# A change to a kernel

A Trainium2 kernel in raw Bass. Each change is traced through the code before it is run; then its result is given, and at the end why.

## The inputs

From the reference program:

~~~python
D_MODEL = 1024
BATCH = 1
SEQ = 2048
DEPTH = 1
DN_HEADS = 4
DN_HEAD_DIM = 128
DN_WIDTH = DN_HEADS * DN_HEAD_DIM
DN_CONV = 5
DN_CHUNK = 64
N_DIR = 2
SWA_Q_HEADS = 8
SWA_KV_HEADS = 2
SWA_HEAD_DIM = 64
SWA_WIDTH = SWA_Q_HEADS * SWA_HEAD_DIM
SWA_KV_WIDTH = SWA_KV_HEADS * SWA_HEAD_DIM
WINDOW = 128
BLOCK = 128
ROPE_THETA = 10000.0
EPS = 1e-6
MIX_WIDTH = DN_WIDTH + SWA_WIDTH
SPLITS = (DN_WIDTH, DN_WIDTH, DN_WIDTH, DN_WIDTH, N_DIR * DN_HEADS, N_DIR * DN_HEADS,
          SWA_WIDTH, SWA_KV_WIDTH, SWA_KV_WIDTH, SWA_WIDTH)
IN_WIDTH = 4 * DN_WIDTH + 2 * N_DIR * DN_HEADS + 2 * SWA_WIDTH + 2 * SWA_KV_WIDTH
CHUNK = 64
N_LEFT_CHUNKS = 8
BAND = (N_LEFT_CHUNKS + 1) * CHUNK
ATT_HEADS = 8
ATT_HEAD_DIM = 64
D_ATT = ATT_HEADS * ATT_HEAD_DIM
D_CONV = D_MODEL // 2
CONV_WIDTH = 3
MAX_REL = 128
N_REL = 2 * MAX_REL + 1
NEG_BIG = -1e30
IN_SIZES = (D_ATT, D_ATT, D_ATT, D_ATT, D_CONV, D_CONV, D_CONV, D_CONV, D_MODEL, D_MODEL)
IN_COLS = sum(IN_SIZES)
def setup_inputs(seed=0):
    out = dict(first_inputs(seed))
    for name, value in second_inputs(seed + 1).items():
        if name != "x":
            out[name + "_2"] = value
    return out
def setup_inputs(seed=0):
    import zlib
    import numpy as np
    out = dict(_drawn_inputs(seed))
    spreads = {}
    factors = {'norm_w': 3.812,
     'dn_out_norm_w': 19.309,
     'swa_q_norm_w': 8.0,
     'swa_k_norm_w': 8.0,
     'swa_sinks': 8.0,
     'rel_bias_2': 64.0,
     'conv_b_2': 64.0,
     'norm_g_2': 8.0,
     'w_att_out_2': 5.694}
    for name, (base, spread) in spreads.items():
        noise = np.random.default_rng([zlib.crc32(name.encode()), seed]).standard_normal(out[name].shape)
        drawn = base * np.exp(spread * noise) if base else spread * noise
        out[name] = __import__('jax').numpy.asarray(drawn.astype(out[name].dtype))
    for name, factor in factors.items():
        out[name] = (out[name] * factor).astype(out[name].dtype)
    return out
~~~

## The kernel

This version passes the check below. Parts that the changes do not touch are left out, as marked.

~~~python
from contextlib import ExitStack
import numpy as np
import concourse.bass as bass
from concourse import mybir
F32 = mybir.dt.float32
F32R = mybir.dt.float32r
I32 = mybir.dt.int32
ALU = mybir.AluOpType
ACT = mybir.ActivationFunctionType
AX_X = mybir.AxisListType.X
P = 128
SEQ = 2048
TILES = SEQ // P
DM = 1024
KT = DM // P
EPS = 1e-6
NCOL = 512
GROUPS = SEQ // NCOL
DN_HEADS = 4
DN_W = DN_HEADS * P
DN_TAPS = 5
DN_TILES = 3 * DN_W // P
GATES = 8
ROW_COLS = 784
ROW_GROUP = ROW_COLS // 2
BETA_AT = 0
SWQ_AT = 16
SWV_AT = SWQ_AT + 640
SW_HEADS = 8
HD = 64
C_ID, C_TRIF, C_TRIB, C_ONES, C_MINF, C_MINB, C_MAXF, C_MAXB = range(8)
# ... lines 32 to 37 stand in the diff
        self.nc, self.name, self.stack, self.used = nc, name, ExitStack(), []
    def __enter__(self):
        self.stack.__enter__()
        return self
    def __exit__(self, *e):
        r = self.stack.__exit__(*e)
        if e[0] is None:
            self.nc.clear_and_free_semaphores(self.used)
            self.nc.all_engine_barrier()
        return r
    def sb(self, name, shape, dt=F32):
        return self.stack.enter_context(self.nc.sbuf_tensor(f"{self.name}_{name}", shape, dt))
    def ps(self, name, shape):
        return self.stack.enter_context(self.nc.psum_tensor(f"{self.name}_{name}", shape, F32))
    def sem(self, name):
        self.used.append(self.nc.alloc_semaphore(f"{self.name}_{name}"))
        engines = (self.nc.gpsimd, self.nc.scalar, self.nc.vector, self.nc.tensor, self.nc.sync)
        engines[len(self.used) % len(engines)].sem_inc(self.used[-1], START)
        return self.used[-1]
    def sems(self, name, n):
        return [self.sem(f"{name}{i}") for i in range(n)]
def split_products(nc, out, parts, first=True, last=True):
    n = len(parts)
    for i, (ah, al, bh, bl) in enumerate(parts):
        nc.tensor.matmul(out, ah, bh, start=(first and i == 0), stop=False)
        nc.tensor.matmul(out, ah, bl, start=False, stop=False)
        mm = nc.tensor.matmul(out, al, bh, start=False, stop=(last and i == n - 1))
    return mm
def of_pair(j, t):
    return 2 * j + t, t % 2, j + t // 2
def tile_pairs(eng, step, peel=1):
# ... lines 69 to 75 left out
def norm_transpose(nc, name, x, norm_row, consts, hi, lo):
    with Ctx(nc, name) as c:
        S = range(4)
# ... lines 79 to 96 left out
        N = TILES // 4
        def pairs(eng, step, first=lambda: None):
# ... lines 99 to 107 left out
        def _(sp):
            for s in S:
                sp.dma_start(xb[s][:], x[s]).then_inc(x_in[s], 16)
                if s == 1:
                    sp.dma_start(wrow[:], norm_row.to_broadcast([P, DM])).then_inc(w_in, 16)
# ... lines 113 to 119 left out
        def _(act):
            def roots(j, p):
                q = p % 2
                for e, (s, u, at) in enumerate(slots(j, p)):
                    act.wait_ge(x_in[s], 16 * u + 16 + START)
                    act.wait_ge(turned[s], u + START)
                    nc.scalar.activation(xs[s][:], xb[s][:], ACT.Square,
                                         accum_out=stat[q][:, 0, e:e + 1]).then_inc(sumsq[q], 1)
                act.wait_ge(var_ready[q], j + p // 2 + 1 + START)
                nc.scalar.activation(stat[q][:, 2, :], stat[q][:, 1, :], ACT.Sqrt).then_inc(rms_ready[q], 1)
            def step(j, p, more):
                if more:
                    roots(j, p + 1)
                for s, u, at in slots(j, p):
                    act.wait_ge(turned[s], u + 1 + START)
                    nc.scalar.copy(hi[:, :, bass.ds(at, P)], pt[s][:].rearrange("p (k t) -> p k t", k=KT)).then_inc(
# ... lines 136 to 138 left out
        def _(dve):
            def norms(j, p):
# ... lines 141 to 143 left out
                nc.vector.tensor_scalar(stat[q][:, 1, :], stat[q][:, 0, :], 1.0 / DM, EPS, ALU.mult,
                                        ALU.add).then_inc(var_ready[q], 1)
# ... lines 146 to 151 left out
            def step(j, p, more):
                if more:
                    norms(j, p + 1)
                for s, u, at in slots(j, p):
                    dve.wait_ge(hi_ready[s], u + 1 + START)
                    nc.vector.tensor_tensor(lo[:, :, bass.ds(at, P)], pt[s][:].rearrange("p (k t) -> p k t", k=KT),
                                            hi[:, :, bass.ds(at, P)].bitcast(F32), ALU.subtract).then_inc(
# ... lines 159 to 162 left out
        def _(pe):
            pe.wait_ge(const_in, 16 + START)
            with pe.Fori(0, N) as j:
                for s in S:
                    pe.wait_ge(xs_ready[s], j + 1 + START)
                    pe.wait_ge(lo_ready[s], j + START)
                    for k in range(KT):
                        at = slice(k * P, (k + 1) * P)
# ... lines 171 to 177 left out
def feature_tile(nc, out, whi, wlo, hi, lo):
    for g in range(GROUPS):
        at = slice(g * NCOL, (g + 1) * NCOL)
        mm = split_products(nc, out[:, at], [(whi[:, k, :], wlo[:, k, :], hi[:, k, at], lo[:, k, at])
                                             for k in range(KT)])
    return mm
def project_conv(nc, w_tiles, conv_w, hi, lo, out):
    PAD = DN_TAPS // 2
    with Ctx(nc, "pc") as c:
# ... lines 187 to 201 left out
        N = DN_TILES // 2
# ... lines 203 to 239 left out
        def _(dve):
# ... lines 241 to 244 left out
            def step(j, more):
                for s in range(2):
# ... lines 247 to 250 left out
                    for t in range(1, DN_TAPS):
                        dve.wait_ge(tap_done[s], j * DN_TAPS + t + START)
                        nc.vector.scalar_tensor_tensor(
                            out=acc[s][:], in0=pre[s][:, t:t + SEQ], scalar=taps[s][:, t:t + 1],
                            in1=acc[s][:], op0=ALU.mult, op1=ALU.add).then_inc(tap_done[s], 1)
# ... lines 256 to 273 left out
def project_rows(nc, name, w_groups, n_groups, width, hi, lo, out, func=ACT.Copy):
    with Ctx(nc, name) as c:
# ... lines 276 to 278 left out
        ob = [c.sb(f"ob{s}", [P, width]) for s in range(2)]
# ... lines 280 to 288 left out
        pieces = [slice(a * KT // 4, (a + 1) * KT // 4) for a in range(4)]
        @block.sync
        def _(sp):
            def store(g, t):
                sp.wait_ge(copied[t % 2], g * H + t // 2 + 1 + START)
                sp.dma_start(out[t, :, bass.ds(g * width, width)], ob[t % 2][:]).then_inc(stored[t % 2], 16)
# ... lines 295 to 310 left out
        def _(act):
            with act.Fori(0, n_groups) as g:
# ... lines 313 to 317 left out
                for t in range(TILES):
# ... lines 319 to 321 left out
                    nc.scalar.activation(ob[s][:], pp[s][:, 0:width], func).then_inc(copied[s], 1)
# ... lines 323 to 330 left out
        def _(pe):
            with pe.Fori(0, n_groups) as g:
                for t in range(TILES):
                    s = t % 2
                    at = slice(t * P, (t + 1) * P)
# ... lines 336 to 343 left out
def delta_prepare(nc, consts, qkv, pack):
    W = DN_W
    with Ctx(nc, "dp") as c:
# ... lines 347 to 376 left out
        def load(sp, j, t):
            sp.dma_start(fm[t % 2][:], qkv[:, :, bass.ds(j * (2 * P) + t * P, P)].rearrange(
# ... lines 379 to 461 left out
        def _(dve):
            def front(j, t, front_waits=True):
# ... lines 464 to 467 left out
                nc.vector.reduce_sum(norm[:, 3, :], sq[:].rearrange("p (m t) -> p m t", m=8), AX_X).then_inc(
                    summed, 1)
                dve.wait_ge(summed, i + 1 + START)
                nc.vector.tensor_scalar(norm[:, 0, :], norm[:, 3, :], EPS, None, ALU.add).then_inc(eps_added, 1)
# ... lines 472 to 481 left out
                for part, frm in ((0, 4), (1, 0)):
                    ins = nc.vector.tensor_tensor(
                        out[s][:, part, :].rearrange("p (h t) -> p h t", h=4),
                        qk[s][:, frm * P:(frm + 4) * P].rearrange("p (h t) -> p h t", h=4),
                        norm[:, 2, frm:frm + 4].unsqueeze(2).to_broadcast([P, 4, P]), ALU.mult)
                ins.then_inc(normed[s], 1)
# ... lines 488 to 493 left out
def delta_gates(nc, consts, rows, dt_bias, a_log, gates):
    N = TILES * GATES
    with Ctx(nc, "dg") as c:
        logits = c.sb("logits", [P, TILES, 2 * GATES])
        tri = c.sb("tri", [P, 3, P])
        bias = c.sb("bias", [P, GATES])
# ... lines 500 to 502 left out
        neg = c.sb("neg", [P, TILES, GATES])
# ... lines 504 to 521 left out
        def _(sp):
# ... lines 523 to 527 left out
            sp.dma_start(bias[:], dt_bias.to_broadcast([P, GATES])).then_inc(loaded, 16)
            sp.dma_start(alog[:], a_log.to_broadcast([P, GATES])).then_inc(loaded, 16)
# ... lines 530 to 536 left out
        def _(act):
            act.wait_ge(loaded, 80 + START)
            nc.scalar.activation(beta[:], logits[:, :, 0:GATES], ACT.Sigmoid).then_inc(act_step, 1)
            nc.scalar.activation(rate[:], alog[:], ACT.Exp).then_inc(act_step, 1)
            act.wait_ge(dve_step, 3 + START)
            nc.scalar.activation(e[:], low[:], ACT.Exp).then_inc(act_step, 1)
# ... lines 543 to 546 left out
            nc.scalar.activation(ecum[:], cum[:], ACT.Exp).then_inc(act_step, 1)
            for d in range(2):
                nc.scalar.activation(pk[:, d, :, G_EREST, :], rest[:, :, 4 * d:4 * d + 4], ACT.Exp)
                act_ins = nc.scalar.activation(
                    pk[:, d, :, G_ETOT, :],
                    sums[:, 1, 0:N].rearrange("p (t g) -> p t g", g=GATES)[:, :, 4 * d:4 * d + 4], ACT.Exp)
# ... lines 553 to 556 left out
        def _(dve):
            bc = [P, TILES, GATES]
            dve.wait_ge(loaded, 80 + START)
            nc.vector.tensor_tensor(x[:], logits[:, :, GATES:2 * GATES], bias[:].unsqueeze(1).to_broadcast(bc),
                                    ALU.add).then_inc(dve_step, 1)
            dve.wait_ge(dve_step, 1 + START)
            nc.vector.tensor_scalar(neg[:], x[:], -1.0, None, ALU.mult).then_inc(dve_step, 1)
            dve.wait_ge(dve_step, 2 + START)
            nc.vector.tensor_tensor(low[:], x[:], neg[:], ALU.min).then_inc(dve_step, 1)
            dve.wait_ge(act_step, 3 + START)
            nc.vector.tensor_scalar(e[:], e[:], 1.0, None, ALU.add).then_inc(dve_step, 1)
            dve.wait_ge(act_step, 4 + START)
            nc.vector.scalar_tensor_tensor(out=soft[:], in0=x[:], scalar=0.0, in1=ln[:], op0=ALU.max,
                                           op1=ALU.add).then_inc(dve_step, 1)
            dve.wait_ge(dve_step, 5 + START)
            nc.vector.tensor_tensor(g[:], soft[:], rate[:].unsqueeze(1).to_broadcast(bc), ALU.mult).then_inc(
# ... lines 573 to 581 left out
            for d in range(2):
                at = slice(4 * d, 4 * d + 4)
# ... lines 584 to 591 left out
        def _(pe):
            pe.wait_ge(dve_step, 7 + START)
            cums = sums[:, 0, 0:N].rearrange("p (t g) -> p t g", g=GATES)
            for d in range(2):
                at = slice(4 * d, 4 * d + 4)
# ... lines 597 to 599 left out
def delta_scan(nc, consts, level_masks, pack, gates, o):
    W = DN_W
    NL = len(LEVELS) - 1
    last = TILES - 1
    with Ctx(nc, "ds") as c:
# ... lines 605 to 609 left out
        D = range(2)
# ... lines 611 to 626 left out
        ob = [c.sb(f"ob{d}", [P, W]) for d in D]
# ... lines 628 to 656 left out
        waited = c.sem("waited")
# ... lines 658 to 665 left out
        def _(sp):
# ... lines 667 to 670 left out
            def step(i, more):
# ... lines 672 to 677 left out
                for d in D:
                    sp.wait_ge(o_copied[d], i + 1 + START)
                    sp.dma_start(o[d, tile_of(d, i)], ob[d][:]).then_inc(stored[d], 16)
# ... lines 681 to 695 left out
        def _(pool):
            def gate(i, d, dst, part, kind):
                nc.gpsimd.tensor_tensor(dst[:], heads(pk[d][:, part, :]),
                                        gt[d][:, kind, :].unsqueeze(2).to_broadcast([P, 4, P]),
# ... lines 700 to 705 left out
            def chunk(i, more):
# ... lines 707 to 713 left out
                for d in D:
                    pool.wait_ge(gated[d], 4 * i + 4 + START)
                    pool.wait_ge(state_done[d], i + START)
                    pool.sem_inc(pool_waited, 1)
# ... lines 718 to 727 left out
        def _(dve):
            dve.wait_ge(const_in, 80 + START)
            id4 = ident[:].unsqueeze(1).to_broadcast([P, 4, P])
# ... lines 731 to 736 left out
            def row_operand(i, d):
                dve.wait_ge(pack_in[d], 32 * i + 32 + START)
                dve.wait_ge(row_done[d], i + START)
                nc.vector.tensor_tensor(tri_g[d][:], tri[:, d, :].unsqueeze(1).to_broadcast([P, 4, P]),
                                        gt[d][:, G_G, :].unsqueeze(2).to_broadcast([P, 4, P]),
                                        ALU.mult).then_inc(row_rhs[d], 1)
            def differences(i, d):
                dve.wait_ge(row_done[d], i + 1 + START)
                dve.wait_ge(a_t_done[d], i + START)
                for h in range(4):
                    at = slice(h * P, (h + 1) * P)
# ... lines 748 to 750 left out
                    ins = nc.vector.scalar_tensor_tensor(out=dec[d][:, 1, h, :], in0=ps[d][:, 3, at],
                                                         scalar=gt[d][:, G_CUM, h:h + 1], in1=valid[:, d, :],
                                                         op0=ALU.subtract, op1=ALU.min)
                ins.then_inc(diff_done[d], 1)
            def first_level(i, d):
                dve.wait_ge(decay_done[d], 2 * i + 2 + START)
                for h in range(4):
                    ins = nc.vector.scalar_tensor_tensor(out=neg_m[d][:, h, :], in0=pk[d][:, 3, h * P:(h + 1) * P],
                                                         scalar=gt[d][:, G_NBETA, h:h + 1],
                                                         in1=dec[d][:, 0, h, :], op0=ALU.mult, op1=ALU.mult)
                ins.then_inc(m_done[d], 1)
                dve.wait_ge(m_done[d], i + 1 + START)
                dve.sem_inc(waited, 1)
                nc.vector.copy_predicated(t1[d][:], masks[:, (1 - d) * len(LEVELS), :].unsqueeze(1).to_broadcast(
                    [P, 4, P]), neg_m[d][:]).then_inc(t1_done[d], 1)
            def chunk(i, more):
                for n in range(NL):
                    for d in D:
                        dve.wait_ge(y_done[d], i * NL + n + 1 + START)
                        dve.sem_inc(waited, 1)
                        nc.vector.copy_predicated(
                            z[d][:, n], masks[:, d * len(LEVELS) + n + 1, :].unsqueeze(1).to_broadcast([P, 4, P]),
# ... lines 773 to 782 left out
                for d in D:
# ... lines 784 to 787 left out
                    for h in range(4):
                        ins = nc.vector.scalar_tensor_tensor(out=state[d][:, h, :], in0=state[d][:, h, :],
                                                             scalar=etot[d][:, h:h + 1],
                                                             in1=ps[d][:, 1, h * P:(h + 1) * P],
                                                             op0=ALU.mult, op1=ALU.add)
                    ins.then_inc(state_done[d], 1)
# ... lines 794 to 803 left out
        def _(act):
            def decays(i, d):
                act.wait_ge(diff_done[d], i + 1 + START)
                nc.scalar.activation(dec[d][:, 0], dec[d][:, 0], ACT.Exp, scale=-1.0).then_inc(decay_done[d], 1)
                nc.scalar.activation(dec[d][:, 1], dec[d][:, 1], ACT.Exp).then_inc(decay_done[d], 1)
            def chunk(i, more):
# ... lines 810 to 827 left out
                for d in D:
                    act.wait_ge(o_done[d], i + 1 + START)
                    act.wait_ge(stored[d], 16 * i + START)
                    nc.scalar.copy(ob[d][:], ps[d][:, 3, :]).then_inc(o_copied[d], 1)
# ... lines 832 to 837 left out
        def _(pe):
            pe.wait_ge(const_in, 80 + START)
            pe.wait_ge(preset, 2 * (2 + NL) + START)
            cols = [slice(h * P, (h + 1) * P) for h in range(4)]
# ... lines 842 to 912 left out
def rope_rows(nc, consts, rows, norm_row, cos, sin, out):
    NH = 10
    W = NH * HD
    with Ctx(nc, "rr") as c:
        ident = c.sb("ident", [P, P])
        wrow = c.sb("wrow", [P, NH, HD])
        S = range(2)
        x = [c.sb(f"x{s}", [P, NH, HD]) for s in S]
        cs = [c.sb(f"cs{s}", [P, 2, HD]) for s in S]
        sq = [c.sb(f"sq{s}", [P, NH, HD]) for s in S]
        st = [c.sb(f"st{s}", [P, 4, NH]) for s in S]
        xn = [c.sb(f"xn{s}", [P, NH, HD]) for s in S]
        xw = [c.sb(f"xw{s}", [P, NH, HD]) for s in S]
        xc = [c.sb(f"xc{s}", [P, NH, HD]) for s in S]
        xr = [c.sb(f"xr{s}", [P, NH, HD]) for s in S]
# ... lines 928 to 944 left out
        def _(sp):
# ... lines 946 to 954 left out
            sp.dma_start(wrow[:], norm_row.to_broadcast([P, W]).rearrange("p (h d) -> p h d", h=NH)).then_inc(
# ... lines 956 to 963 left out
        def _(pool):
# ... lines 965 to 969 left out
            def step(j, t, follow):
# ... lines 971 to 976 left out
                for a, b in ((0, 32), (32, 0)):
                    nc.gpsimd.tensor_tensor(xr[s][:, :, a:a + 32], xw[s][:, :, b:b + 32],
                                            cs[s][:, 1, a:a + 32].unsqueeze(1).to_broadcast([P, NH, 32]),
# ... lines 980 to 983 left out
        def _(dve):
            def sums(j, t):
                i, s, u = of_pair(j, t)
                dve.wait_ge(m["squared"][s], u + 1 + START)
                nc.vector.reduce_sum(st[s][:, 0, :], sq[s][:], AX_X).then_inc(m["summed"][s], 1)
                dve.wait_ge(m["summed"][s], u + 1 + START)
                nc.vector.tensor_scalar(st[s][:, 1, :], st[s][:, 0, :], 1.0 / HD, EPS, ALU.mult,
                                        ALU.add).then_inc(m["eps_added"][s], 1)
            def norm(j, t):
# ... lines 993 to 996 left out
                nc.vector.tensor_tensor(xn[s][:], x[s][:], st[s][:, 3, :].unsqueeze(2).to_broadcast([P, NH, HD]),
# ... lines 998 to 1003 left out
                nc.vector.tensor_tensor(xc[s][:], xw[s][:], cs[s][:, 0, :].unsqueeze(1).to_broadcast([P, NH, HD]),
                                        ALU.mult).then_inc(m["cosed"][s], 1)
            def rotate(j, t):
# ... lines 1007 to 1010 left out
                nc.vector.tensor_tensor(y[s][:, 0:4, :].rearrange("p a (g d) -> p g a d", g=2),
                                        xc[s][:, 0:8, :].rearrange("p (g a) d -> p g a d", g=2),
                                        xr[s][:, 0:8, :].rearrange("p (g a) d -> p g a d", g=2), ALU.add)
                nc.vector.tensor_tensor(y[s][:, 4, :].rearrange("p (g d) -> p g d", g=2), xc[s][:, 8:10, :],
                                        xr[s][:, 8:10, :], ALU.add).then_inc(m["rotated"][s], 1)
# ... lines 1016 to 1034 left out
                act.wait_ge(m["stored"][s], 16 * u + START)
                nc.scalar.copy(yt[s][:].rearrange("p a t -> p (a t)"), pt[s][:, 0:5 * P]).then_inc(m["copied"][s], 1)
                act.wait_ge(m["copied"][s], u + 1 + START)
                act.dma_start(out[i], yt[s][:]).then_inc(m["stored"][s], 16)
            root(0, 0)
            tile_pairs(act, step)
        @block.tensor
        def _(pe):
            pe.wait_ge(const_in, 32 + START)
            with pe.Fori(0, H) as j:
                for s in S:
                    pe.wait_ge(m["rotated"][s], j + 1 + START)
                    pe.wait_ge(m["copied"][s], j + START)
                    for a in range(5):
                        mm = nc.tensor.transpose(pt[s][:, a * P:(a + 1) * P], y[s][:, a, :], ident[:])
                    mm.then_inc(m["turned"][s], 1)
def attention(nc, name, consts, load_tile, n_kt, bias_of, bias_shape, load_bias, sink_rows, head_at, shapes, span, out,
              ahead_load=None):
    nq, nk_tiles, vw = shapes
    first, end, ahead = span
    scale = float(HD) ** -0.5
    S = range(2)
    with Ctx(nc, name) as c:
        ident = c.sb("ident", [P, P])
        bias = c.sb("bias", bias_shape)
        sink = c.sb("sink", [P, 2, 8])
        qr = c.sb("qr", [P, nq, SEQ])
        kr = c.sb("kr", [P, nk_tiles, SEQ])
        vr = c.sb("vr", [P, TILES, vw])
# ... lines 1064 to 1070 stand in the diff
        den = [c.sb(f"den{s}", [P, 4, 8]) for s in S]
        ob = [c.sb(f"ob{s}", [P, 8, HD]) for s in S]
        bank = 512 if n_kt * P <= 512 else 1024
        s_ps = [c.ps(f"s{s}", [P, bank]) for s in S]
        t_ps = c.ps("t", [P, 1024])
        o_ps = [c.ps(f"o{half}", [P, 4, P]) for half in S]
        const_in = c.sem("const_in")
        tile_in = c.sem("tile_in")
        ahead_in = c.sem("ahead_in")
        sink_neg = c.sem("sink_neg")
        pool_waited = c.sem("pool_waited")
# ... lines 1082 to 1090 stand in the diff
        weighed = c.sem("weighed")
        sink_diff = c.sems("sink_diff", 2)
        sink_exp = c.sems("sink_exp", 2)
        den_sum = c.sems("den_sum", 2)
        den_inv = c.sems("den_inv", 2)
        normed = c.sems("normed", 2)
        half_done = c.sems("half_done", 2)
        stored = c.sems("stored", 2)
        block = c.stack.enter_context(nc.Block())
        sinks = sink_rows is not None
        n_const = 2 + 2 * sinks
        LD = load_tile.n_dma
        def wait(eng, sem, count):
            if not (isinstance(count, int) and count <= 0):
                eng.wait_ge(sem, count + START)
        def fixed(t):
            lo = max(0, t + ahead + 1 - n_kt)
            n = min(TILES, t + ahead + 1) - lo
            return t, t // 2, t % 2, lo, n, (n_kt - (t + ahead + 1 - lo)) * P
        def in_loop(j, t):
            return 2 * j + t, j + t // 2, t % 2, 2 * j + (t + ahead + 1 - n_kt), n_kt, 0
        def program(eng, tile, flush=None):
            for t in range(first):
                tile(fixed(t - 1) if t else None, fixed(t), fixed(t + 1))
            with eng.Fori(0, (end - first) // 2) as j:
                for t in (first, first + 1):
                    tile(in_loop(j, t - 1), in_loop(j, t), in_loop(j, t + 1))
            for t in range(end, TILES):
                tile(fixed(t - 1), fixed(t), fixed(t + 1) if t + 1 < TILES else None)
            if flush:
                flush(fixed(TILES - 1))
        def lagged(before, now, h, lag):
            return (now, h - lag) if h >= lag else (before, h - lag + 8)
        @block.sync
        def _(sp):
            load_tile(sp, 0, qr, kr, vr, tile_in)
            sp.dma_start(ident[:], consts[:, C_ID * P:(C_ID + 1) * P]).then_inc(const_in, 16)
            load_bias(sp, bias).then_inc(const_in, 16)
            if sinks:
                for a in range(2):
                    sp.dma_start(sink[:, a, :], sink_rows.to_broadcast([P, 8])).then_inc(const_in, 16)
            with sp.Fori(1, TILES) as t:
                sp.wait_ge(tile_in, t * (LD * 16) + START)
                load_tile(sp, t, qr, kr, vr, tile_in)
            if ahead_load:
                sp.dma_start(ahead_load[0], ahead_load[1]).then_inc(ahead_in, 16)
                sp.wait_ge(ahead_in, 16 + START)
            for s in S:
                sp.wait_ge(stored[s], 16 * TILES // 2 + START)
        def tile_loaded(eng, t):
            if isinstance(t, int):
                eng.wait_ge(tile_in, LD * 16 * min(TILES, t + ahead + 1) + START)
            else:
                eng.wait_ge(tile_in, t * (LD * 16) + LD * 16 * (ahead + 1) + START)
        @block.gpsimd
        def _(pool):
            def tile(before, now, after):
                t, u, s, lo, n, b0 = now
# ... lines 1149 to 1155 stand in the diff
        def _(pe):
            pe.wait_ge(const_in, 16 * n_const + START)
            def scores(now, h):
                t, u, s, lo, n, b0 = now
                N = 8 * t + h
# ... lines 1161 to 1167 stand in the diff
                    w = min(512, n * P - a)
                    mm = nc.tensor.matmul(s_ps[h % 2][:, a:a + w], q[s][rows, qi, :], k[s][rows, ki, a:a + w],
                                          start=True, stop=True)
                mm.then_inc(scored, 1)
            def turn(now, h):
                t, u, s, lo, n, b0 = now
                N = 8 * t + h
                pe.wait_ge(exp_done, N + 1 + START)
                wait(pe, pt_copied, N)
                for a in range(n):
                    mm = nc.tensor.transpose(t_ps[:, a * P:(a + 1) * P], pr[h % 2][:, a * P:(a + 1) * P], ident[:])
                mm.then_inc(turned, 1)
            def values(now, h):
                t, u, s, lo, n, b0 = now
                N = 8 * t + h
# ... lines 1183 to 1192 stand in the diff
                    scores(now, h)
                    for lag, work in ((2, turn), (3, values)):
                        which, hh = lagged(before, now, h, lag)
                        if which:
                            work(which, hh)
            def flush(last):
                turn(last, 6)
                values(last, 5)
                turn(last, 7)
                values(last, 6)
                values(last, 7)
            program(pe, tile, flush)
        @block.vector
        def _(dve):
            def stage_k(now, a):
                t, u, s, lo, n, b0 = now
                if a == 0:
                    tile_loaded(dve, t)
                nc.vector.tensor_copy(k[s][:, a, 0:n * P], kr[:, a, bass.ds(lo * P, n * P)]).then_inc(k_staged[s], 1)
            def denominators(now):
                t, u, s, lo, n, b0 = now
                dve.wait_ge(exp_done, 8 * t + 8 + START)
                if sinks:
                    dve.wait_ge(sink_exp[s], u + 1 + START)
                    nc.vector.tensor_tensor(den[s][:, 0, :], den[s][:, 0, :], den[s][:, 2, :], ALU.add).then_inc(
                        den_sum[s], 1)
                    dve.wait_ge(den_sum[s], u + 1 + START)
                nc.vector.reciprocal(den[s][:, 3, :], den[s][:, 0, :]).then_inc(den_inv[s], 1)
                dve.wait_ge(den_inv[s], u + 1 + START)
            def finish(now, half):
                t, u, s, lo, n, b0 = now
# ... lines 1224 to 1243 stand in the diff
                for h in range(8):
# ... lines 1245 to 1260 stand in the diff
                        denominators(before)
                        finish(before, 0)
                    if h == 4 and before:
                        finish(before, 1)
                    if after and 4 <= h < 4 + nk_tiles:
                        stage_k(after, h - 4)
            def flush(last):
                if sinks:
                    sink_minus_max(last)
                denominators(last)
                finish(last, 0)
                finish(last, 1)
            dve.wait_ge(const_in, 16 * n_const + START)
            if sinks:
                nc.vector.tensor_scalar(sink[:, 1, :], sink[:, 1, :], -1.0, None, ALU.mult).then_inc(sink_neg, 1)
                dve.wait_ge(sink_neg, 1 + START)
            for a in range(nk_tiles):
                stage_k(fixed(0), a)
            program(dve, tile, flush)
# ... lines 1280 to 1295 stand in the diff
                act.wait_ge(turned, N + 1 + START)
                wait(act, weighed, N - 1)
                nc.scalar.copy(prt[h % 2][:, 0:n * P], t_ps[:, 0:n * P]).then_inc(pt_copied, 1)
            def sink_exponent(now):
                t, u, s, lo, n, b0 = now
                act.wait_ge(sink_diff[s], u + 1 + START)
                nc.scalar.activation(den[s][:, 2, :], den[s][:, 1, :], ACT.Exp).then_inc(sink_exp[s], 1)
            def store(now):
                t, u, s, lo, n, b0 = now
                act.wait_ge(normed[s], u + 1 + START)
                act.dma_start(out[t].rearrange("p (h d) -> p h d", h=8), ob[s][:]).then_inc(stored[s], 16)
            def tile(before, now, after):
                for h in range(8):
                    which, hh = lagged(before, now, h, 2)
                    if which:
                        copy_turned(which, hh)
                    exponent(now, h)
                    if h == 1 and sinks and before:
                        sink_exponent(before)
                    if h == 6 and before:
                        store(before)
            def flush(last):
                copy_turned(last, 6)
                copy_turned(last, 7)
                if sinks:
                    sink_exponent(last)
                store(last)
            program(act, tile, flush)
def mix_output(nc, consts, delta_o, norm_row, sw_o, gate_rows, raw, x, out):
    W = DN_W
    with Ctx(nc, "mo") as c:
        S = range(2)
# ... lines 1328 to 1358 left out
        def _(sp):
# ... lines 1360 to 1368 left out
            sp.dma_start(wrow[:], norm_row.to_broadcast([P, P])).then_inc(const_in, 16)
# ... lines 1370 to 1377 left out
        def _(pool):
            with pool.Fori(0, H) as j:
                for s in S:
                    pool.wait_ge(m["rows_in"][s], 64 * j + 64 + START)
                    nc.gpsimd.tensor_tensor(of[s][:, 0, :], of[s][:, 0, :], of[s][:, 1, :], ALU.add).then_inc(
# ... lines 1383 to 1387 left out
        def _(dve):
            def rows(j, t):
# ... lines 1390 to 1392 left out
                nc.vector.reduce_sum(st[s][:, 0, :], of[s][:, 1, :].rearrange("p (h d) -> p h d", h=4), AX_X).then_inc(
                    m["summed"][s], 1)
                dve.wait_ge(m["summed"][s], u + 1 + START)
                nc.vector.tensor_scalar(st[s][:, 1, :], st[s][:, 0, :], 1.0 / P, EPS, ALU.mult, ALU.add).then_inc(
# ... lines 1397 to 1400 left out
                nc.vector.tensor_tensor(mix[s][:, 0:W].rearrange("p (h d) -> p h d", h=4),
                                        of[s][:, 0, :].rearrange("p (h d) -> p h d", h=4),
                                        st[s][:, 3, :].unsqueeze(2).to_broadcast(h4), ALU.mult).then_inc(
# ... lines 1404 to 1406 left out
                nc.vector.tensor_tensor(mv, mv, wrow[:].unsqueeze(1).to_broadcast(h4), ALU.mult).then_inc(
# ... lines 1408 to 1416 left out
            def step(j, t, follow):
# ... lines 1418 to 1424 left out
                nc.vector.tensor_tensor(xin[s][:], pp[s][:], xin[s][:], ALU.add).then_inc(m["added"][s], 1)
            for a in range(4):
                at = slice(a * KT // 4, (a + 1) * KT // 4)
# ... lines 1428 to 1436 left out
        def _(act):
# ... lines 1438 to 1453 left out
            for a in range(4):
                at = slice(a * KT // 4, (a + 1) * KT // 4)
# ... lines 1456 to 1486 left out
def project_features(nc, name, w_tiles, n_tiles, hi, lo, out, func):
    with Ctx(nc, name) as c:
        raw, whi, wlo = weight_tiles(c)
        S = range(2)
        ob = [c.sb(f"ob{s}", [P, SEQ]) for s in S]
# ... lines 1492 to 1499 left out
        N = n_tiles // 2
        @block.sync
        def _(sp):
            def step(j, more):
# ... lines 1504 to 1507 left out
                for s in S:
                    sp.wait_ge(copied[s], j + 1 + START)
                    sp.dma_start(out[2 * j + s], ob[s][:]).then_inc(stored[s], 16)
# ... lines 1511 to 1518 left out
        def _(act):
# ... lines 1520 to 1522 left out
            def step(j, more):
                for s in S:
# ... lines 1525 to 1528 left out
                    nc.scalar.activation(ob[s][:], pp[s][:], func).then_inc(copied[s], 1)
# ... lines 1530 to 1548 left out
def project_gated_conv(nc, w_tiles, conv_w, hi, lo, out):
    PAD = 2
    with Ctx(nc, "gc") as c:
        raw, whi, wlo = weight_tiles(c)
        S = range(2)
# ... lines 1554 to 1573 left out
        N = 4
# ... lines 1575 to 1618 left out
        def _(dve):
# ... lines 1620 to 1628 left out
            def step(i, more):
# ... lines 1630 to 1636 left out
                nc.vector.tensor_scalar(acc[:], gu[:, 0:SEQ], cw[:, bass.ds(i, 1), 0].rearrange("p a -> p a"),
                                        cw[:, bass.ds(i, 1), 3].rearrange("p a -> p a"), ALU.mult,
                                        ALU.add).then_inc(conv_done, 1)
                for t in (1, 2):
                    dve.wait_ge(conv_done, 3 * i + t + START)
                    nc.vector.scalar_tensor_tensor(out=acc[:], in0=gu[:, t:t + SEQ], scalar=cw[:, bass.ds(i, 1), t],
                                                   in1=acc[:], op0=ALU.mult, op1=ALU.add).then_inc(conv_done, 1)
# ... lines 1644 to 1667 left out
def merge_branches(nc, consts, att_o, z_rows, yconv, w_att, w_conv, sig, out):
    K4 = 4
    with Ctx(nc, "mb") as c:
        S = range(2)
# ... lines 1672 to 1716 left out
        with ExitStack() as first:
# ... lines 1718 to 1749 left out
            def _(act):
                for k in range(K4):
                    act.dma_start(cr[k], yconv[k]).then_inc(c_in[k], 16)
                for half in range(2):
                    with act.Fori(half * H // 2, (half + 1) * H // 2) as j:
                        for s in S:
                            act.wait_ge(turned[s], j + 1 + START)
                            nc.scalar.copy(ahi[:, :, bass.ds(j * (2 * P) + s * P, P)],
                                           pt[s][:].rearrange("p (k t) -> p k t", k=K4)).then_inc(a_hi[s], 1)
                    for k in (2 * half, 2 * half + 1):
# ... lines 1760 to 1763 left out
            def _(dve):
                for half in range(2):
                    with dve.Fori(half * H // 2, (half + 1) * H // 2) as j:
                        for s in S:
                            at = bass.ds(j * (2 * P) + s * P, P)
# ... lines 1769 to 1771 left out
                    for k in (2 * half, 2 * half + 1):
# ... lines 1773 to 1800 left out
        def _(pe):
            def emit(i, s):
                pe.wait_ge(w_lo, i + 1 + START)
                for out_ps, h, l, k0, done, free in ((pa, ahi, alo, 0, prod_a, a_done), (pc, chi, clo, K4, prod_c, c_done)):
                    pe.wait_ge(free, i + START)
                    for g in range(GROUPS):
                        at = slice(g * NCOL, (g + 1) * NCOL)
# ... lines 1808 to 1820 left out
        def _(dve):
            def step(i, s, more):
# ... lines 1823 to 1832 left out
                nc.vector.tensor_tensor(yb[:], ya[:], yb[:], ALU.add).then_inc(m_done, 1)
# ... lines 1834 to 1838 left out
def final_output(nc, m_fm, w_out, x, norm_row, out):
    with Ctx(nc, "fo") as c:
        S = range(2)
# ... lines 1842 to 1861 left out
        def load_m(sp, j, t):
            i, s, u = of_pair(j, t)
            sp.dma_start(mt[s][:], m_fm[:, :, bass.ds(j * (2 * P) + t * P, P)].rearrange("k p t -> p k t")).then_inc(
# ... lines 1865 to 1869 left out
        def _(sp):
# ... lines 1871 to 1883 left out
            for a in range(4):
                at = slice(a * KT // 4, (a + 1) * KT // 4)
                sp.dma_start(raw[:, at, :], w_out[:, at, :]).then_inc(w_in[a], 16)
            load_m(sp, 0, 1)
            sp.dma_start(wrow[:], norm_row.to_broadcast([P, DM])).then_inc(const_in, 16)
# ... lines 1889 to 1894 left out
        def _(act):
# ... lines 1896 to 1900 left out
            def step(j, t, follow):
# ... lines 1902 to 1906 left out
                nc.scalar.activation(y[s][:], total[s][:], ACT.Square, accum_out=st[s][:, 0:1]).then_inc(
# ... lines 1908 to 1911 left out
            for a in range(4):
                at = slice(a * KT // 4, (a + 1) * KT // 4)
# ... lines 1914 to 1917 left out
        def _(dve):
# ... lines 1919 to 1923 left out
            def step(j, t, follow):
# ... lines 1925 to 1929 left out
                nc.vector.tensor_tensor(total[s][:], pp[s][:], xin[s][:], ALU.add).then_inc(m["added"][s], 1)
                dve.wait_ge(m["squared"][s], u + 1 + START)
                nc.vector.tensor_scalar(st[s][:, 1:2], st[s][:, 0:1], 1.0 / DM, EPS, ALU.mult,
                                        ALU.add).then_inc(m["eps_added"][s], 1)
# ... lines 1934 to 1939 left out
            for a in range(4):
                at = slice(a * KT // 4, (a + 1) * KT // 4)
# ... lines 1942 to 1960 left out
def build(nc, d, out, scratch, stage=lambda name: True):
# ... lines 1962 to 1969 left out
    if stage("dense1"):
        with nc.sbuf_tensor("h_hi", [P, KT, SEQ], F32R) as hi, nc.sbuf_tensor("h_lo", [P, KT, SEQ], F32R) as lo:
# ... lines 1972 to 1995 left out
    if stage("dense2"):
        with nc.sbuf_tensor("h2_hi", [P, KT, SEQ], F32R) as hi, nc.sbuf_tensor("h2_lo", [P, KT, SEQ], F32R) as lo:
# ... lines 1998 to 2006 left out
        merge_branches(nc, d["consts"], att_o, z_rows, yconv_fm, d["w_att2"], d["w_conv2"], sig_fm, m_fm)
    if stage("final"):
        final_output(nc, m_fm, d["w_out2"], x1, d["final_norm"], out)
def chunk_attention(nc, d, qk_fm, v_rows, out):
    def load_tile(sp, t, qr, kr, vr, sem):
        at = bass.ds(t * P, P)
        sp.dma_start(qr[:, :, at], qk_fm[0:4, :, at].rearrange("m p t -> p m t")).then_inc(sem, 16)
        sp.dma_start(kr[:, :, at], qk_fm[4:8, :, at].rearrange("m p t -> p m t")).then_inc(sem, 16)
        sp.dma_start(vr[:, bass.ds(t, 1), :], v_rows[t].unsqueeze(1)).then_inc(sem, 16)
    load_tile.n_dma = 3
    attention(nc, "ca", d["consts"], load_tile, 5, lambda bias, h: bias[:, h, :], [P, 8, 5 * P],
              lambda sp, bias: sp.dma_start(bias[:], d["rel_bias"]), None,
              lambda h: (h // 2, h // 2, h % 2, HD * h), (4, 4, 512), (5, TILES - 1, 0), out)
def window_attention(nc, d, rope_fm, rows, out, ahead_load):
    def load_tile(sp, t, qr, kr, vr, sem):
        at = bass.ds(t * P, P)
        sp.dma_start(qr[:, :, at], rope_fm[t, :, 0:4, :]).then_inc(sem, 16)
        sp.dma_start(kr[:, :, at], rope_fm[t, :, 4:5, :]).then_inc(sem, 16)
        sp.dma_start(vr[:, bass.ds(t, 1), :], rows[t, :, SWV_AT:SWV_AT + P].unsqueeze(1)).then_inc(sem, 16)
    load_tile.n_dma = 3
    attention(nc, "wa", d["consts"], load_tile, 3, lambda bias, h: bias, [P, 3 * P],
              lambda sp, bias: sp.dma_start(bias[:], d["consts"][:, C_BAND * P:(C_BAND + 3) * P]), d["sinks"],
              lambda h: (h % 4, 0, h // 4, 64 * (h // 4)), (4, 1, P), (2, TILES - 2, 1), out,
              ahead_load)
def host_layout(inputs):
    a = {k: np.asarray(v) for k, v in inputs.items()}
    w, w2 = a["w_in"][0], a["w_in_2"][0]
    nq = 3 * DN_W
    r = np.arange(P)
    low = r[:, None] <= r[None, :]
    big = np.float32(3e38)
    band = np.concatenate([np.where(r[None, :] >= r[:, None], 0, -big), np.zeros((P, P)),
                           np.where(r[None, :] <= r[:, None], 0, -big)], axis=1)
    consts = np.concatenate([np.eye(P), low, low.T, np.ones((P, P)), np.where(low, 0, -big),
                             np.where(low.T, 0, -big), np.where((~low), 0, big), np.where(~low.T, 0, big),
                             band], axis=1).astype(np.float32)
    m = []
    for flip in (False, True):
        for b in LEVELS:
            R, C = r[:, None] // b, r[None, :] // b
            k = (R % 2 == 0) & (C == R + 1)
            m.append(k.T if flip else k)
    inv_freq = np.float32(10000.0) ** (-np.arange(0, HD, 2, dtype=np.float32) / HD)
    ang = np.arange(SEQ, dtype=np.float32)[:, None] * inv_freq[None, :]
    ang = np.concatenate([ang, ang], axis=1)
    sign = np.where(np.arange(HD) < HD // 2, -1, 1).astype(np.float32)
    rel = np.clip(r[:, None] + 4 * P - np.arange(5 * P)[None, :], -128, 128) + 128
    rel_bias = np.ascontiguousarray(a["rel_bias_2"][0][:, rel].transpose(1, 0, 2))
    rel_bias[64:, :, 0:64] = -1e30
    rel_bias[:64, :, 576:] = -1e30
    def tiles_of(m):
        return groups(m, P)
    def groups(m, width):
        k = m.shape[0] // P
        return np.ascontiguousarray(m.reshape(k, P, m.shape[1] // width, width).transpose(2, 1, 0, 3))
    return {
        "x": a["x"].reshape(TILES, P, DM),
        "norm_w": a["norm_w"].reshape(1, DM),
        "w_fm1": np.ascontiguousarray(w[:, :nq].reshape(KT, P, DN_TILES, P).transpose(2, 1, 0, 3)),
        "w_gate1": groups(np.concatenate([w[:, nq:nq + 512], w[:, -512:]], axis=1), 512),
        "w_rows1": groups(w[:, nq + 512:-512], ROW_GROUP),
        "rope_norm": np.concatenate([np.tile(a["swa_q_norm_w"][0], 8), np.tile(a["swa_k_norm_w"][0], 2)]).reshape(1, 640),
        "dn_norm": a["dn_out_norm_w"].reshape(1, P),
        "w_out1": groups(a["w_out"][0], DM)[0],
        "norm_g": a["norm_g_2"].reshape(1, DM),
# ... lines 2072 to 2074 left out
        "w_gc2": np.ascontiguousarray(tiles_of(w2[:, 2048:4096]).reshape(4, 4, P, KT, P)[[1, 2, 0, 3]].transpose(
            1, 0, 2, 3, 4)).reshape(16, P, KT, P),
        "conv2": np.ascontiguousarray(np.concatenate([a["conv_w_2"][0], a["conv_b_2"]], axis=0).reshape(
# ... lines 2078 to 2084 left out
        "cos": np.cos(ang).reshape(TILES, P, HD).astype(np.float32),
        "sin": (np.sin(ang) * sign).reshape(TILES, P, HD).astype(np.float32),
        "sinks": a["swa_sinks"].reshape(1, 8),
        "conv1": np.ascontiguousarray(a["dn_conv_w"][0].T).reshape(DN_TILES, P, DN_TAPS),
# ... lines 2089 to 2091 left out
        "level_masks": np.stack(m, axis=1).astype(np.int32),
# ... lines 2093 to 2106 left out
~~~

## The check

Each version is built for the chip and then run in the instruction-level simulator with its race detector on. The run must end, and the outputs must be finite and agree with the reference within bounds. A version can fail by a data race, a semaphore race, a deadlock, NaN or inf, wrong values, a read of memory that it has not written, or a refusal by the build. The simulator fills memory that was never written with NaN and refuses most reads of bytes that still belong to an earlier tile.

## Change 1, to the kernel above

~~~diff
--- before.py
+++ after.py
@@ -32,6 +32,7 @@
 C_BAND = 8
 N_CONST = 11
 LEVELS = (1, 2, 4, 8, 16, 32, 64)
+HUGE = 3e38
 START = 1
 class Ctx:
     def __init__(self, nc, name):
@@ -1064,7 +1065,7 @@
         q = [c.sb(f"q{s}", [P, nq, P]) for s in S]
         k = [c.sb(f"k{s}", [P, nk_tiles, n_kt * P]) for s in S]
         v = [c.sb(f"v{s}", [P, n_kt, vw]) for s in S]
-        sc = [c.sb(f"sc{s}", [P, n_kt * P]) for s in S]
+        neg = [c.sb(f"neg{s}", [P, n_kt * P]) for s in S]
         pr = [c.sb(f"pr{s}", [P, n_kt * P]) for s in S]
         prt = [c.sb(f"prt{s}", [P, n_kt * P]) for s in S]
         nmx = [c.sb(f"nmx{s}", [P, 8]) for s in S]
@@ -1082,9 +1083,8 @@
         qv_staged = c.sems("qv_staged", 2)
         k_staged = c.sems("k_staged", 2)
         scored = c.sem("scored")
-        biased = c.sem("biased")
         max_done = c.sem("max_done")
-        sink_max = c.sem("sink_max")
+        waited = c.sem("waited")
         exp_done = c.sem("exp_done")
         turned = c.sem("turned")
         pt_copied = c.sem("pt_copied")
@@ -1149,7 +1149,8 @@
                 tile_loaded(pool, t)
                 wait(pool, weighed, 8 * (t - 1))
                 pool.sem_inc(pool_waited, 1)
-                nc.gpsimd.tensor_copy(q[s][:], qr[:, :, bass.ds(t * P, P)]).then_inc(qv_staged[s], 1)
+                nc.gpsimd.tensor_scalar(q[s][:], qr[:, :, bass.ds(t * P, P)], scale, None, ALU.mult).then_inc(
+                    qv_staged[s], 1)
                 nc.gpsimd.tensor_copy(v[s][:, 0:n, :], vr[:, bass.ds(lo, n), :]).then_inc(qv_staged[s], 1)
             program(pool, tile)
         @block.tensor
@@ -1161,7 +1162,7 @@
                 if h == 0:
                     pe.wait_ge(qv_staged[s], 2 * u + 2 + START)
                     pe.wait_ge(k_staged[s], u * nk_tiles + nk_tiles + START)
-                wait(pe, biased, N - 1)
+                wait(pe, max_done, N - 1)
                 qi, ki, g, vi = head_at(h)
                 rows = slice(64 * g, 64 * g + 64)
                 for a in range(0, n * P, 512):
@@ -1183,10 +1184,10 @@
                 pe.wait_ge(pt_copied, N + 1 + START)
                 if h % 4 == 0:
                     wait(pe, half_done[h // 4], t)
-                v0 = head_at(h)[3] // P * P
+                v0 = head_at(h)[3]
                 for a in range(n):
-                    mm = nc.tensor.matmul(o_ps[h // 4][:, h % 4, :], prt[h % 2][:, a * P:(a + 1) * P],
-                                          v[s][:, a, v0:v0 + P], start=(a == 0), stop=(a == n - 1))
+                    mm = nc.tensor.matmul(o_ps[h // 4][:, h % 4, 0:HD], prt[h % 2][:, a * P:(a + 1) * P],
+                                          v[s][:, a, v0:v0 + HD], start=(a == 0), stop=(a == n - 1))
                 mm.then_inc(weighed, 1)
             def tile(before, now, after):
                 for h in range(8):
@@ -1224,20 +1225,16 @@
                 dve.wait_ge(weighed, 8 * t + 4 * half + 4 + START)
                 if half == 0:
                     wait(dve, stored[s], 16 * u)
-                offsets = [head_at(4 * half + i)[3] % P for i in range(4)]
-                step = 1 if len(set(offsets)) == 1 else 2
-                for i in range(step):
-                    at = slice(4 * half + i, 4 * half + 4, step)
-                    ins = nc.vector.tensor_tensor(
-                        ob[s][:, at, :], o_ps[half][:, i::step, offsets[i]:offsets[i] + HD],
-                        den[s][:, 3, at].unsqueeze(2).to_broadcast([P, 4 // step, HD]), ALU.mult)
-                ins.then_inc(half_done[half], 1)
+                at = slice(4 * half, 4 * half + 4)
+                nc.vector.tensor_tensor(ob[s][:, at, :], o_ps[half][:, :, 0:HD],
+                                        den[s][:, 3, at].unsqueeze(2).to_broadcast([P, 4, HD]),
+                                        ALU.mult).then_inc(half_done[half], 1)
                 if half:
                     dve.wait_ge(half_done[half], t + 1 + START)
                     dve.sem_inc(normed[s], 1)
             def sink_minus_max(now):
                 t, u, s, lo, n, b0 = now
-                dve.wait_ge(sink_max, 8 * t + 8 + START)
+                dve.wait_ge(max_done, 8 * t + 8 + START)
                 nc.vector.tensor_tensor(den[s][:, 1, :], nmx[s][:], sink[:, 0, :], ALU.add).then_inc(sink_diff[s], 1)
             def tile(before, now, after):
                 t, u, s, lo, n, b0 = now
@@ -1245,16 +1242,11 @@
                     N = 8 * t + h
                     dve.wait_ge(scored, N + 1 + START)
                     wait(dve, exp_done, N - 1)
-                    nc.vector.scalar_tensor_tensor(out=sc[h % 2][:, 0:n * P], in0=s_ps[h % 2][:, 0:n * P],
-                                                   scalar=scale, in1=bias_of(bias, h)[:, b0:b0 + n * P],
-                                                   op0=ALU.mult, op1=ALU.add).then_inc(biased, 1)
-                    dve.wait_ge(biased, N + 1 + START)
-                    nc.vector.tensor_reduce(nmx[s][:, h:h + 1], sc[h % 2][:, 0:n * P], AX_X, ALU.max,
-                                            negate=True).then_inc(max_done, 1)
-                    if sinks:
-                        dve.wait_ge(max_done, N + 1 + START)
-                        nc.vector.tensor_tensor(nmx[s][:, h:h + 1], nmx[s][:, h:h + 1], sink[:, 1, h:h + 1],
-                                                ALU.min).then_inc(sink_max, 1)
+                    dve.sem_inc(waited, 1)
+                    nc.vector.tensor_tensor_reduce(neg[h % 2][:, 0:n * P], s_ps[h % 2][:, 0:n * P],
+                                                   bias_of(bias, h)[:, b0:b0 + n * P], -1.0,
+                                                   sink[:, 1, h:h + 1] if sinks else HUGE, ALU.add, ALU.min,
+                                                   nmx[s][:, h:h + 1]).then_inc(max_done, 1)
                     if h == 0 and sinks and before:
                         sink_minus_max(before)
                     if h == 2 and before:
@@ -1280,16 +1272,15 @@
         @block.scalar
         def _(act):
             act.wait_ge(const_in, 16 * n_const + START)
-            maximum = sink_max if sinks else max_done
             def exponent(now, h):
                 t, u, s, lo, n, b0 = now
                 N = 8 * t + h
-                act.wait_ge(maximum, N + 1 + START)
+                act.wait_ge(max_done, N + 1 + START)
                 wait(act, turned, N - 1)
                 if h == 0:
                     wait(act, normed[s], u)
-                nc.scalar.activation(pr[h % 2][:, 0:n * P], sc[h % 2][:, 0:n * P], ACT.Exp, bias=nmx[s][:, h:h + 1],
-                                     accum_out=den[s][:, 0, h:h + 1]).then_inc(exp_done, 1)
+                nc.scalar.activation(pr[h % 2][:, 0:n * P], neg[h % 2][:, 0:n * P], ACT.Exp, bias=nmx[s][:, h:h + 1],
+                                     scale=-1.0, accum_out=den[s][:, 0, h:h + 1]).then_inc(exp_done, 1)
             def copy_turned(now, h):
                 t, u, s, lo, n, b0 = now
                 N = 8 * t + h
~~~

### Trace

1. Hunks in order.
   - Global `HUGE = 3e38`.
   - `sc[2]` becomes `neg[2]`, same shape `[P, n_kt*P]`.
   - Semaphores `biased` and `sink_max` go; `waited` arrives.
   - Pool: the `q[s]` copy becomes a multiply by `scale`.
   - PE `scores`: waits on `max_done` in place of `biased`.
   - PE `values`: 64 columns of `v` into `o_ps[h // 4][:, h % 4, 0:HD]`.
   - DVE `finish`: one `tensor_tensor` over four heads; `sink_minus_max` waits on `max_done`.
   - DVE `tile`: three instructions become one `tensor_tensor_reduce`, preceded by `dve.sem_inc(waited, 1)`.
   - ACT `exponent`: reads `neg` with `scale=-1.0` and waits on `max_done`.

2. Names and space. `neg` has the bytes of `sc`; one fewer semaphore is used. `HUGE` is a module constant defined before any call. Does an old name survive? `sc`, `biased`, `sink_max` and `maximum` each occur only on lines the diff replaces; the attention body is fully visible between excerpt and diff. `Ctx.sem` picks the START engine from `len(self.used) % len(engines)`, so that engine shifts for later semaphores, but each still gets exactly one START increment ahead of the Block. Nothing waits on `waited`, so its increments can satisfy no wait.

3. Query scaling. `scale = 64 ** -0.5 = 0.125`, a power of two, so scaling q before the product gives the same scores as scaling after it, barring underflow. The operands `q[s]` and `qr[:, :, bass.ds(t*P, P)]` are both SBUF, fp32, `[128, 4, 128]`, so GpSimd never touches PSUM. The instruction still raises `qv_staged[s]` by 1, followed by the `v` copy's 1; PE at u=0 waits 2+START, at u=7 waits 16+START. Overwriting `q[s]` at tile t still waits `weighed >= 8*(t-1)`: at t=2 that is 8, meaning every value product of tile 0 is complete, hence its score products too. Is the scale applied twice? The old DVE `scalar=scale` is removed, so only once.

4. Score buffer reuse. `wait(pe, max_done, N - 1)`: for N=0 and N=1 there is no static wait; N=2 needs 1, the completion of the reduce for head 0, the only reader of `s_ps[0]`. N=9 needs 8, the reduce of N=7, which used slot 1. The last, N=127, needs 126, which is N=125. In the looped tiles the count is an expression and is waited on. `s_ps` slots span 512 or 1024 fp32, one or two whole banks, so PE writing one slot and DVE reading the other use different banks.

5. Does this form a cycle? DVE for N waits `scored` N+1 and `exp_done` N-1. PE for scores N needs `max_done` N-1. ACT for N needs `max_done` N+1 and `turned` N-1. For N=2: PE needs reduce 0; DVE needs score 2 and exp 0; exp 0 needs reduce 0. Turn of N-2 is issued after scores N, so `turned` for head 0 (count 1) comes after scores 2, which need only reduce 0. ACT exponent 2 needs `turned` 1, available. The chain is strictly backward.

6. The new instruction. Operands: out `neg` in SBUF, in0 `s_ps` in PSUM, in1 the bias in SBUF, multiplier -1.0, initial value `sink[:, 1, h:h+1]` or HUGE, ops add and min, result `nmx[s][:, h:h+1]`. Only one tensor input is PSUM, within the limit the Trainium skill's PSUM page gives for VectorE; every operand starts at partition 0. The argument positions read as out, in0, in1, scale, scalar, op0, op1, accumulator; that gives neg = -(s+b) and nmx = min(start, neg). The exact builder signature is not printed, and this is the residual uncertainty.

7. Arithmetic by hand. With sinks, `sink[:, 1, :]` was multiplied by -1, so nmx = min(-sink, -max) = -max(sink, max), what the old reduce plus min produced. Without sinks, HUGE = 3e38 exceeds any unmasked -(s+b). Exponent: exp(-1*neg + nmx) = exp(s+b-max), identical to before. Can a mask overflow? The band value is -3e38, so neg is 3e38 and the activation argument is about -3e38 plus a modest number, below 3.4e38 in magnitude; exp gives 0. The `rel_bias` -1e30 is smaller still. Each row has its own unmasked key, so the minimum is a real score or sink.

8. Ordering for the new outputs. `neg[h%2]` at N overwrites data read by exponent N-2; `exp_done` N-1 covers it. `nmx[s]` column h at tile t was read by exponent two tiles earlier, covered as well; `sink_minus_max` of tile t-2 read it on DVE, and its result feeds `sink_exp`, which `denominators` awaits during tile t-1, so it is finished. Removed waits: `biased` ordered two DVE instructions that are now one; `max_done` ordered the extra min, now folded in. `sink_minus_max` waits 8t+8 on `max_done`, at t=0 eight reduces, all columns of `nmx`. The sink operand is ready because DVE waits `sink_neg` at 1+START before the program. ACT's `max_done` N+1 covers both `neg` and `nmx`, since both come from the instruction carrying the increment.

9. Why the `sem_inc`? The two waits precede it on the same queue, and the pattern matches `dve.sem_inc(waited, 1)` ahead of `copy_predicated`. The reduce is behind it in queue order, so it cannot start before the waits have passed.

10. Value products. Window heads: `head_at(h)[3]` is 0 for h 0..3 and 64 for 4..7, slices 0:64 and 64:128 of width 128. Chunk heads: 0, 64, ..., 448, ending at 512 of 512. Output is `[128, 64]` at columns 0, 128, 256, 384 of one 2 KiB bank. The `start` of the next head clears that bank's bits, yet the prior head's group has already ended and its data stays, as the Trainium skill says on zero regions.

11. `finish` reads `o_ps[half][:, :, 0:HD]`, shape `[128, 4, 64]`, exactly the written columns; columns 64..127 are never read. The old per-head offset was 64*(h%2) or 64*(h//4) and is no longer needed. The wait `weighed` 8t+4*half+4 covers all four heads; `half_done` rises once per half, so `values` waiting t and `normed` at t+1 keep their counts. Half 0's output write is complete before `normed`. That point deserves a check: PE's next-tile `half_done[0]` does not order the store. Half 1 follows half 0 on the strict FIFO engine, and its completion is awaited before `normed`; half 0's status is the same relation the unchanged increment structure had.

12. Weighing. Shapes, values and counts all close. The riskiest new access is the fused reduce from `s_ps` into `neg` and `nmx`, closed by `wait(dve, exp_done, N - 1)` and `wait(pe, max_done, N - 1)`. The builder's signature and treatment of a pointer initial value remain unprinted. The forecast is a pass.

Verdict before the run: it passes the check (chance of passing: 83 in 100).

### Result

The version failed with a semaphore race.

~~~text
SemaphoreRace: DVE (I-13117) increments semaphore 110:wa_max_done from 2 to 3 and is not ordered after PE (I-4585)'s wait for it >= 2, which can be met by Activation (I-4423) (incremented it to 1) and also by this update: on hardware the wait may pass after either.
~~~

## Trying a fix

PE's wait for 2 is `wait(pe, max_done, N - 1)` at N=2. It counts the START increment and reduce 0; the update from 2 to 3 is reduce 1. Were START late, reduces 0 and 1 would meet the wait instead. Step 2 saw the START engine shift but called it harmless: without `biased`, `max_done` is semaphore 11 rather than 12, so `engines[11 % 5]` is scalar, no longer vector. Old `biased` also started on scalar, but `dve.wait_ge(biased, N + 1 + START)` ordered DVE behind it. Now DVE meets Activation first through `exp_done`, at N=2, too late for reduce 1. DVE must see START before its reduces; one wait ahead of `program` supplies that, whichever engine starts it. The other shifted semaphores have earlier chains to their START engines.

~~~diff
--- before.py
+++ after.py
@@ -1269,4 +1269,5 @@
             for a in range(nk_tiles):
                 stage_k(fixed(0), a)
+            dve.wait_ge(max_done, START)
             program(dve, tile, flush)
         @block.scalar
~~~

Before any reduce, `max_done` can only go from 0 to 1, by Activation's START, so the new wait cannot be met otherwise and cannot deadlock. Every reduce then follows START, and reduce 1 follows reduce 0 in DVE order, so it comes after all that PE's wait counted. Both attention calls gain the wait; no count or space changes. The remaining risk is a fault hidden behind this one, in the fused reduce's values or its pointer start value. Chance of passing: 85 in 100.

The patched version passed the check.

The pass confirms that making DVE wait for the preset of `max_done` before its first reduce is enough; it does not show the patched version on a chip, where it was not run. The patch cures the fault and gives up no part of the change. One clause of the try is false: "DVE meets Activation first through `exp_done`". Its wait on `const_in` already takes in that semaphore's preset from Activation, though not the later one.

## Why change 1 failed

For a wait for at least a count, an increment that it did not count is safe if ordered after the wait, or after the increments that the wait counted; the checker tests this. Before the change, vector preset `max_done` itself.

On a chip harm is unclear: either route includes reduce 0 if DVE increments land in order; the Trainium skill's PSUM page gives VectorE a strict FIFO queue, from which that order is inferred (not run on a chip).

The trace in hindsight. Step 2 noticed that the START engine "shifts for later semaphores, but each still gets exactly one START increment ahead of the Block", and closed on the count. It assumed that standing ahead of the Block orders the preset before other engines' increments. Asking what DVE had heard from Activation before reduces 0 and 1 would have shown only earlier presets, such as that of `const_in`.

Step 8 wrote "`biased` ordered two DVE instructions that are now one", which is true but incomplete. The removed `dve.wait_ge(biased, N + 1 + START)` also held back the next head's increment until the preset of `biased` had landed. Step 4 treated the count for N=2 as "the completion of the reduce for head 0" without asking which increments could make it up. Step 5 tested only for a cycle. Step 12 then took the new access as closed by `wait(pe, max_done, N - 1)`, the wait that races. The patched version shows no second fault.

To carry over. When a change removes an engine's wait on its own semaphore, moves a cross-engine wait to another semaphore, or shifts which engine presets one, list the increments that each wait counts, presets from other engines included, and find what orders every further increment after the wait or after those counted.
